# Weight ring of the trunk kernel: low parts placed over the raw weights, loads paced by the matmuls, query columns ordered by the DMAs

A Trainium2 kernel in raw Bass, reviewed for correctness before it was run.

## The reference

~~~python
import jax, jax.numpy as jnp
from jax import lax
import numpy as np
D_MODEL = 1024
BATCH = 1
SEQ = 256
DEPTH = 2
N_META = 16
N_HEADS = 16
N_KV_HEADS = 4
HEAD_DIM = 64
GQA_GROUP = N_HEADS // N_KV_HEADS
WINDOW = 128
BLOCK = 128
FRONT_PAD = (-N_META) % BLOCK
POOL_WINDOWS = (2, 4, 8, 16)
N_POOL_GROUPS = len(POOL_WINDOWS)
POOL_GROUP_DIM = D_MODEL // 8
POOL_DIM = N_POOL_GROUPS * POOL_GROUP_DIM
Q_DIM = N_HEADS * HEAD_DIM
KV_DIM = N_KV_HEADS * HEAD_DIM
IN_COLS = POOL_DIM + Q_DIM + 2 * KV_DIM + 2 * D_MODEL
SPLITS = [POOL_DIM, POOL_DIM + Q_DIM, POOL_DIM + Q_DIM + KV_DIM,
          POOL_DIM + Q_DIM + 2 * KV_DIM, POOL_DIM + Q_DIM + 2 * KV_DIM + D_MODEL]
D_FF = ((8 * D_MODEL // 3 + 127) // 128) * 128
RMS_EPS = 1e-6
NEG_INF = -1e30
FFN1_PRE, FFN1_POST, MIX_PRE, MIX_POST, FFN2_PRE, FFN2_POST = range(6)
kernel_name = "hybrid_pool_swa_gated_macaron"
def rmsnorm(x, g):
    xf = x.astype(jnp.float32)
    y = xf * lax.rsqrt(jnp.mean(xf * xf, axis=-1, keepdims=True) + RMS_EPS)
    return (y * g.astype(jnp.float32)).astype(x.dtype)
def swiglu(x, w_in, w_out):
    gate, up = jnp.split(x @ w_in, 2, axis=-1)
    return (jax.nn.silu(gate) * up) @ w_out
def alibi_slopes():
    m = 2.0 ** (-8.0 * np.arange(1, N_HEADS + 1) / N_HEADS)
    return jnp.asarray(m, dtype=jnp.float32).reshape(N_KV_HEADS, GQA_GROUP)
def pool_mixer(u, w_grp, scale, w_proj):
    B, L, _ = u.shape
    ug = u.reshape(B, L, N_POOL_GROUPS, POOL_GROUP_DIM)
    cs = jnp.cumsum(ug.astype(jnp.float32), axis=1)
    cs = jnp.pad(cs, ((0, 0), (1, 0), (0, 0), (0, 0)))
    t1 = jnp.arange(1, L + 1, dtype=jnp.int32)[:, None]
    win = jnp.asarray(POOL_WINDOWS, dtype=jnp.int32)[None, :]
    lag = jnp.maximum(t1 - win, 0)
    lagged = cs[:, lag, jnp.arange(N_POOL_GROUPS)[None, :], :]
    count = jnp.minimum(t1, win).astype(jnp.float32)
    pooled = (cs[:, 1:] - lagged) / count[None, :, :, None]
    mixed = (pooled - ug.astype(jnp.float32)).astype(u.dtype)
    mixed = jnp.einsum('blgc,gcd->blgd', mixed, w_grp).reshape(B, L, POOL_DIM) * scale
    return mixed @ w_proj
def swa_attention(q, k, v, sinks):
    B, L = q.shape[0], q.shape[1]
    Lp = L + FRONT_PAD
    nb = Lp // BLOCK
    padf = lambda a: jnp.pad(a, ((0, 0), (FRONT_PAD, 0), (0, 0), (0, 0)))
    qb = padf(q).reshape(B, nb, BLOCK, N_KV_HEADS, GQA_GROUP, HEAD_DIM)
    kb = padf(k).reshape(B, nb, BLOCK, N_KV_HEADS, HEAD_DIM)
    vb = padf(v).reshape(B, nb, BLOCK, N_KV_HEADS, HEAD_DIM)
    shift = lambda a: jnp.concatenate([jnp.zeros_like(a[:, :1]), a[:, :-1]], axis=1)
    kk = jnp.concatenate([shift(kb), kb], axis=2)
    vv = jnp.concatenate([shift(vb), vb], axis=2)
    k_meta, v_meta = k[:, :N_META], v[:, :N_META]
    scale = HEAD_DIM ** -0.5
    s_band = jnp.einsum('bnqkgd,bnskd->bnkgqs', qb, kk,
                        preferred_element_type=jnp.float32) * scale
    s_meta = jnp.einsum('bnqkgd,bmkd->bnkgqm', qb, k_meta,
                        preferred_element_type=jnp.float32) * scale
    q_pos = jnp.arange(Lp, dtype=jnp.int32).reshape(nb, BLOCK)
    k_pos = (jnp.arange(nb, dtype=jnp.int32)[:, None] - 1) * BLOCK + jnp.arange(2 * BLOCK, dtype=jnp.int32)[None, :]
    dist = q_pos[:, :, None] - k_pos[:, None, :]
    band_ok = (dist >= 0) & (dist < WINDOW) & (k_pos[:, None, :] >= FRONT_PAD)
    alibi_d = jnp.where(k_pos[:, None, :] >= FRONT_PAD + N_META, dist, 0).astype(jnp.float32)
    slopes = alibi_slopes()
    bias_band = jnp.where(band_ok[:, None, None],
                          -slopes[None, :, :, None, None] * alibi_d[:, None, None],
                          NEG_INF)
    s_band = s_band + bias_band[None]
    meta_pos = FRONT_PAD + jnp.arange(N_META, dtype=jnp.int32)
    meta_ok = (q_pos[:, :, None] - meta_pos[None, None, :]) >= WINDOW
    s_meta = jnp.where(meta_ok[None, :, None, None], s_meta, NEG_INF)
    sink = sinks.astype(jnp.float32).reshape(N_KV_HEADS, GQA_GROUP)[None, None, :, :, None, None]
    sink = jnp.broadcast_to(sink, s_band.shape[:-1] + (1,))
    logits = jnp.concatenate([s_band, s_meta, sink], axis=-1)
    probs = jax.nn.softmax(logits, axis=-1).astype(v.dtype)
    p_band = probs[..., :2 * BLOCK]
    p_meta = probs[..., 2 * BLOCK:2 * BLOCK + N_META]
    out = (jnp.einsum('bnkgqs,bnskd->bnqkgd', p_band, vv)
           + jnp.einsum('bnkgqm,bmkd->bnqkgd', p_meta, v_meta))
    return out.reshape(B, Lp, Q_DIM)[:, FRONT_PAD:]
def setup_inputs(seed: int = 0) -> dict:
    key = jax.random.key(seed)
    ks = jax.random.split(key, 13)
    nrm = lambda k, shape, fan_in: jax.random.normal(k, shape, jnp.float32) * (fan_in ** -0.5)
    x = jax.random.normal(ks[0], (BATCH, SEQ, D_MODEL), jnp.float32)
    meta_tokens = jax.random.normal(ks[1], (N_META, D_MODEL), jnp.float32)
    norm_g = 1.0 + 0.05 * jax.random.normal(ks[2], (DEPTH, 6, D_MODEL), jnp.float32)
    ffn_w_in = nrm(ks[3], (DEPTH, 2, D_MODEL, 2 * D_FF), D_MODEL)
    ffn_w_out = nrm(ks[4], (DEPTH, 2, D_FF, D_MODEL), D_FF)
    w_in = nrm(ks[5], (DEPTH, D_MODEL, IN_COLS), D_MODEL)
    pool_w_grp = nrm(ks[6], (DEPTH, N_POOL_GROUPS, POOL_GROUP_DIM, POOL_GROUP_DIM), POOL_GROUP_DIM)
    pool_scale = 1.0 + 0.05 * jax.random.normal(ks[7], (DEPTH, POOL_DIM), jnp.float32)
    w_pool_proj = nrm(ks[8], (DEPTH, POOL_DIM, D_MODEL), POOL_DIM)
    sinks = 0.5 * jax.random.normal(ks[9], (DEPTH, N_HEADS), jnp.float32)
    w_attn_proj = nrm(ks[10], (DEPTH, Q_DIM, D_MODEL), Q_DIM)
    w_o = nrm(ks[11], (DEPTH, D_MODEL, D_MODEL), D_MODEL)
    return {"x": x, "meta_tokens": meta_tokens, "norm_g": norm_g,
            "ffn_w_in": ffn_w_in, "ffn_w_out": ffn_w_out, "w_in": w_in,
            "pool_w_grp": pool_w_grp, "pool_scale": pool_scale,
            "w_pool_proj": w_pool_proj, "sinks": sinks,
            "w_attn_proj": w_attn_proj, "w_o": w_o}
def reference(x, meta_tokens, norm_g, ffn_w_in, ffn_w_out, w_in, pool_w_grp,
              pool_scale, w_pool_proj, sinks, w_attn_proj, w_o):
    B = x.shape[0]
    meta = jnp.broadcast_to(meta_tokens.astype(x.dtype)[None], (B, N_META, D_MODEL))
    h = jnp.concatenate([meta, x], axis=1)
    L = h.shape[1]
    for l in range(DEPTH):
        g = norm_g[l]
        h = h + 0.5 * rmsnorm(swiglu(rmsnorm(h, g[FFN1_PRE]), ffn_w_in[l, 0], ffn_w_out[l, 0]), g[FFN1_POST])
        hn = rmsnorm(h, g[MIX_PRE])
        u_pool, q, k, v, gate_pool, gate_attn = jnp.split(hn @ w_in[l], SPLITS, axis=-1)
        y_pool = pool_mixer(u_pool, pool_w_grp[l], pool_scale[l], w_pool_proj[l])
        attn = swa_attention(q.reshape(B, L, N_HEADS, HEAD_DIM),
                             k.reshape(B, L, N_KV_HEADS, HEAD_DIM),
                             v.reshape(B, L, N_KV_HEADS, HEAD_DIM), sinks[l])
        y_attn = attn @ w_attn_proj[l]
        merged = jax.nn.sigmoid(gate_pool) * y_pool + jax.nn.sigmoid(gate_attn) * y_attn
        h = h + rmsnorm(merged @ w_o[l], g[MIX_POST])
        h = h + 0.5 * rmsnorm(swiglu(rmsnorm(h, g[FFN2_PRE]), ffn_w_in[l, 1], ffn_w_out[l, 1]), g[FFN2_POST])
    return h[:, N_META:]
_drawn_inputs = setup_inputs
def setup_inputs(seed=0):
    import zlib
    import numpy as np
    out = dict(_drawn_inputs(seed))
    spreads = {}
    factors = {'sinks': 5.523}
    for name, (base, spread) in spreads.items():
        noise = np.random.default_rng([zlib.crc32(name.encode()), seed]).standard_normal(out[name].shape)
        drawn = base * np.exp(spread * noise) if base else spread * noise
        out[name] = __import__('jax').numpy.asarray(drawn.astype(out[name].dtype))
    for name, factor in factors.items():
        out[name] = (out[name] * factor).astype(out[name].dtype)
    return out
~~~

## The kernel before

This version passed the check below.

Parts that the change does not touch are left out, as marked.

~~~python
from contextlib import ExitStack
import numpy as np
import concourse.bass as bass
from concourse import mybir
F32 = mybir.dt.float32
F32R = mybir.dt.float32r
ALU = mybir.AluOpType
ACT = mybir.ActivationFunctionType
AX_X = mybir.AxisListType.X
ds = bass.ds
P = 128
D = 1024
SEQ = 256
META = 16
T = META + SEQ
DEPTH = 2
HEADS, KV_HEADS, DH = 16, 4, 64
WINDOW = 128
POOL_WINDOWS = (2, 4, 8, 16)
GROUPS = len(POOL_WINDOWS)
POOL_DIM = GROUPS * P
Q_DIM = HEADS * DH
KV_DIM = KV_HEADS * DH
FF = ((8 * D // 3 + 127) // 128) * 128
EPS = 1e-6
KD = D // P
KF = FF // P
UW = 2 * P
RING = 4
OUT_K = (6, 5, 6, 5)
OUT_K0 = (0, 6, 11, 17)
B1, B2 = slice(META, META + P), slice(META + P, T)
BAND = T + META + P
FAR = 1e33
PAD = POOL_WINDOWS[-1]
U_FFN_IN = (0, 66)
U_FFN_OUT = (22, 88)
U_K, U_V, U_Q, U_POOL, U_GATE, U_PP, U_AP, U_WO = 38, 39, 40, 44, 46, 54, 58, 62
UNITS = 104
N_IN, N_OUT = FF * 2 // UW, 16
assert N_IN == 22 and sum(OUT_K) == KF and UNITS % RING == 0
T_FFN_IN, T_FFN_OUT = (0, 108), (44, 152)
T_KV, T_Q, T_POOL, T_GATE, T_PP, T_AP, T_WO = 52, 56, 64, 68, 84, 92, 100
TILES = 160
F_FFN_IN, F_FFN_OUT = (0, 54), (22, 76)
F_KV, F_Q, F_POOL, F_GATE, F_PP, F_AP, F_WO = 26, 28, 32, 34, 42, 46, 50
FINISHERS = 80
FFN_LAG = 8
TR0 = FFN_LAG - 4
NORMS = 6
def slopes():
    return [2.0 ** (-8.0 * (h + 1) / HEADS) for h in range(HEADS)]
def head_at(i):
    tile, side = divmod(i, 2)
    group, t = divmod(tile, 4)
    return 8 * group + 4 * side + t
def kv_at(i):
    tile, side = divmod(i, 2)
    return 2 * (tile // 4) + side
def unit_k(u):
    for first in U_FFN_OUT:
        if first <= u < first + N_OUT:
            return OUT_K[(u - first) % 4]
    return GROUPS if U_PP <= u < U_AP else KD
def unit_dmas(u):
    return 2 if U_Q <= u < U_POOL else 4 if U_AP <= u < U_WO else 1
SLOT_DMAS = [sum(unit_dmas(u) for u in range(s, UNITS, RING)) for s in range(RING)]
def landed_at(u, layer, more=0):
    upto = sum(unit_dmas(v) for v in range(u % RING, u + 1, RING))
    return (layer * SLOT_DMAS[u % RING] + upto + more) * 16
def trunk(nc, x, meta_tokens, norm_g, ffn_w_in, ffn_w_out, w_in, pool_w_grp, pool_scale, w_pool_proj,
          sinks, w_attn_proj, w_o, geometry, out):
    with ExitStack() as ctx:
        def sb(name, shape, dt=F32):
            return ctx.enter_context(nc.sbuf_tensor(name, shape, dt))
        def sem(name):
            return ctx.enter_context(nc.semaphore(name))
        raw = sb("raw", [P, RING, KD * UW])
        w_hi = sb("w_hi", [P, RING, KD * UW], F32R)
        w_lo = sb("w_lo", [P, RING, KD * UW], F32R)
        h = sb("h", [P, KD, T])
        x_hi = sb("x_hi", [P, KD, T], F32R)
        x_lo = sb("x_lo", [P, KD, T], F32R)
        y = sb("y", [P, KD, T])
        sq = sb("sq", [P, 2, T])
        acc = sb("acc", [P, T])
        r = sb("r", [P, T])
        tmp = sb("tmp", [P, 2, PAD + T])
        var = sb("var", [P, 4])
        rt = sb("rt", [P, 4])
        half = sb("half", [P, 4])
        ident = sb("ident", [P, P])
        ones = sb("ones", [P, 1])
        g_all = sb("g_all", [P, DEPTH * NORMS * KD + DEPTH * GROUPS])
        g_cur = sb("g_cur", [P, NORMS * KD])
        half_g = sb("half_g", [P, KD])
        g_next = sb("g_next", [P, KD])
        scale_cur = sb("scale_cur", [P, GROUPS])
        sink_all = sb("sink_all", [P, DEPTH * HEADS])
        sink_cur = sb("sink_cur", [P, HEADS])
        geo = sb("geo", [P, BAND + META + GROUPS * PAD])
        distance = geo[:, 0:BAND]
        causal0 = geo[0:META, BAND:BAND + META]
        ramp = geo[:, BAND + META:].rearrange("p (g t) -> p g t", g=GROUPS)
        def sizes(items):
            return sum(-(-int(np.prod(s[1:])) * 4 // 32) * 32 for _, s, _ in items)
        ffn_items = [("hid_hi", [P, KF, T], F32R), ("hid_lo", [P, KF, T], F32R), ("gate_r", [P, 2, T], F32),
                     ("silu", [P, 2, T], F32), ("up_r", [P, 2, T], F32), ("hid_f", [P, 2, T], F32)]
        mix_items = [("kT", [P, 2, T], F32), ("v_tok", [P, 2, KV_DIM], F32), ("v_meta", [META, KV_DIM], F32),
                     ("v_pair", [4 * META, 2, P], F32),
                     ("gates", [P, 2 * KD, T], F32), ("pool_u", [P, GROUPS, PAD + T], F32),
                     ("z_hi", [P, GROUPS, T], F32R),
                     ("z_lo", [P, GROUPS, T], F32R), ("o_hi", [P, KD, T], F32R), ("o_lo", [P, KD, T], F32R),
                     ("s", [P, 3, BAND], F32), ("pT", [P, 2, 3 * P], F32), ("pT_meta", [4 * META, 2, 2 * P], F32),
                     ("s0", [32, HEADS, 32], F32), ("stats0", [META, 4, HEADS], F32),
                     ("stats", [P, 3, 8], F32), ("w_grp", [P, GROUPS, P], F32)]
        arena_bytes = max(sizes(ffn_items), sizes(mix_items))
        arena = sb("arena", [P, arena_bytes // 4])
        base = nc.sbuf_base - arena_bytes
        def place(items):
            at, placed = base, []
            for name, shape, dt in items:
                placed.append(nc.alloc_sbuf_tensor_at(name, shape, dt, offset=at))
                at += sizes([(name, shape, dt)])
            return placed
        hid_hi, hid_lo, gate_r, silu, up_r, hid_f = place(ffn_items)
        (kT, v_tok, v_meta, v_pair, gates, pool_u, z_hi, z_lo, o_hi, o_lo, s_buf, pT, pT_meta, s0, stats0,
# ... lines 128 to 139 left out
        bank = [ctx.enter_context(nc.psum_tensor(f"bank{b}", [P, 512], F32)) for b in range(8)]
# ... lines 141 to 143 left out
        S_SUM, S_BC = 0, 128
        inputs_in = sem("inputs_in")
        second_half_in = sem("second_half_in")
        geo_in = sem("geo_in")
        raw_landed = [sem(f"raw_landed{s}") for s in range(RING)]
        w_grp_in = sem("w_grp_in")
        out_stored = sem("out_stored")
        consts = sem("consts")
        hi_done = sem("hi_done")
        lo_done = sem("lo_done")
        unit_done = sem("unit_done")
        first_done = sem("first_done")
        tile_read = sem("tile_read")
# ... lines 157 to 163 left out
        xhi_ready = sem("xhi_ready")
        xlo_ready = sem("xlo_ready")
        sq_done = sem("sq_done")
        acc_done = sem("acc_done")
        ssq_done = sem("ssq_done")
        var_ready = sem("var_ready")
        rt_ready = sem("rt_ready")
        bcast_done = sem("bcast_done")
        r_ready = sem("r_ready")
        silu_done = sem("silu_done")
        hf_ready = sem("hf_ready")
        hid_hi_ready = sem("hid_hi_ready")
        hid_ready = sem("hid_ready")
        v_spread = sem("v_spread")
        v_turned = sem("v_turned")
        v_ready = sem("v_ready")
        s0_done = sem("s0_done")
        s0_step = sem("s0_step")
        s0_exp = sem("s0_exp")
        score_done = sem("score_done")
        biased = sem("biased")
        row_max = sem("row_max")
        neg_max = sem("neg_max")
        exp_done = sem("exp_done")
        den_ready = sem("den_ready")
        inv_ready = sem("inv_ready")
        p_ready = sem("p_ready")
        pT_done = sem("pT_done")
        pT_ready = sem("pT_ready")
        o_done = sem("o_done")
        ohi_ready = sem("ohi_ready")
        olo_ready = sem("olo_ready")
        tanh_done = sem("tanh_done")
        win_step = sem("win_step")
        win_done = sem("win_done")
        mixed_ready = sem("mixed_ready")
        grp_done = sem("grp_done")
        zhi_ready = sem("zhi_ready")
        zlo_ready = sem("zlo_ready")
        merged = sem("merged")
        final_T = sem("final_T")
        out_ready = sem("out_ready")
        out_late = sem("out_late")
        def split_parts(u, halves=False):
            s, n = u % RING, unit_k(u) * UW
            if not U_Q <= u < U_POOL:
                cuts = (0, n // 2, n) if halves else (0, n)
                return [(raw[:, s, a:b], w_hi[:, s, a:b], w_lo[:, s, a:b]) for a, b in zip(cuts, cuts[1:])]
            from_raw = raw[:, s, :].rearrange("p (k s t c) -> p t k s c", s=2, t=2, c=DH)
            to_hi, to_lo = (w[:, s, :].rearrange("p (k t s c) -> p t k s c", s=2, t=2, c=DH) for w in (w_hi, w_lo))
            return [(from_raw[:, t], to_hi[:, t], to_lo[:, t]) for t in range(2)]
        block = ctx.enter_context(nc.Block())
        WIN_STEPS = sum(g + 2 for g in range(GROUPS))
        @block.sync
        def _(sp):
            sp.dma_start(first_x[:, :, 0:D // 2], x[0, :, 0:D // 2].rearrange("(b p) d -> p b d", b=2)
                         ).then_inc(inputs_in, 16)
            sp.dma_start(first_meta, meta_tokens).then_inc(inputs_in, 16)
            sp.dma_start(first_rows[0:DEPTH * NORMS * KD, :], norm_g.rearrange("l n (k p) -> (l n k) p", p=P)
                         ).then_inc(inputs_in, 16)
            sp.dma_start(first_rows[DEPTH * NORMS * KD:n_rows, :], pool_scale.rearrange("l (g p) -> (l g) p", p=P)
                         ).then_inc(inputs_in, 16)
            sp.dma_start(first_x[:, :, D // 2:D], x[0, :, D // 2:D].rearrange("(b p) d -> p b d", b=2)
                         ).then_inc(second_half_in, 16)
            def slot_free(u, l, more=0):
                sp.wait_ge(lo_done, l * UNITS + u + 1 + more)
            def load(u, src, dst=None):
                s = u % RING
                to = raw[:, s, 0:unit_k(u) * UW].rearrange("p (k c) -> p k c", c=UW) if dst is None else dst
                sp.dma_start(to, src).then_inc(raw_landed[s], 16)
            def ffn_loads(l, f):
                w1 = ffn_w_in[ds(l, 1), f].rearrange("o (k p) n -> p (o k) n", p=P)
                w2 = ffn_w_out[ds(l, 1), f].rearrange("o (k p) n -> p (o k) n", p=P)
                u0 = U_FFN_IN[f]
                for j in range(2):
                    slot_free(u0 + j, l)
                    load(u0 + j, w1[:, :, j * FF:j * FF + UW])
                with sp.Fori(0, N_IN - 5, 4) as i:
                    for j in range(4):
                        slot_free(u0 + 2 + j, l, i)
                        load(u0 + 2 + j, w1[:, :, ds(i * (UW // 2) + (UW * (1 + j // 2) + j % 2 * FF), UW)])
                u0 = U_FFN_OUT[f]
                with sp.Fori(0, N_OUT - 3, 4) as i:
                    for j in range(4):
                        slot_free(u0 + j, l, i)
                        load(u0 + j, w2[:, OUT_K0[j]:OUT_K0[j] + OUT_K[j], ds(i * (UW // 4), UW)])
            with sp.Fori(0, DEPTH) as l:
                ffn_loads(l, 0)
                w = w_in[ds(l, 1)].rearrange("o (k p) n -> p (o k) n", p=P)
                q0, k0 = POOL_DIM, POOL_DIM + Q_DIM
                v0, g0 = k0 + KV_DIM, k0 + 2 * KV_DIM
                for u in range(U_K, U_PP):
                    slot_free(u, l)
                    if u == U_POOL:
                        sp.wait_ge(unit_done, l * UNITS + U_K + RING)
                        sp.dma_start(w_grp[:, :, :], pool_w_grp[ds(l, 1)].rearrange("o g c d -> c (o g) d")
                                     ).then_inc(w_grp_in, 16)
                    if U_Q <= u < U_POOL:
                        c = q0 + (8 * ((u - U_Q) // 2) + 2 * ((u - U_Q) % 2)) * DH
                        to = raw[:, u % RING, :].rearrange("p (k s c) -> p k s c", s=2, c=P)
                        for side in range(2):
                            load(u, w[:, :, c + side * 4 * DH:c + side * 4 * DH + P], to[:, :, side, :])
                    else:
                        c = (k0 if u == U_K else v0 if u == U_V else (u - U_POOL) * UW if u < U_GATE
                             else g0 + (u - U_GATE) * UW)
                        load(u, w[:, :, c:c + UW])
                wp = w_pool_proj[ds(l, 1)].rearrange("o (k p) n -> p (o k) n", p=P)
                for m in range(4):
                    slot_free(U_PP + m, l)
                    load(U_PP + m, wp[:, :, m * UW:(m + 1) * UW])
                wa = w_attn_proj[ds(l, 1)].rearrange("o (g s t f) n -> g s f (o t) n", g=2, s=2, t=4)
                for m in range(4):
                    u = U_AP + m
                    slot_free(u, l)
                    to = raw[:, u % RING, :].rearrange("p (g t c) -> p g t c", g=2, t=4)
                    for g in range(2):
                        for side in range(2):
                            load(u, wa[g, side, :, :, m * UW:(m + 1) * UW], to[side * DH:(side + 1) * DH, g])
                wo = w_o[ds(l, 1)].rearrange("o (k p) n -> p (o k) n", p=P)
                for m in range(4):
                    slot_free(U_WO + m, l)
                    load(U_WO + m, wo[:, :, m * UW:(m + 1) * UW])
                ffn_loads(l, 1)
            for half_d in range(2):
                for b in range(2):
                    if half_d == 1 and b == 1:
                        sp.wait_ge(out_late, 1)
                    else:
                        sp.wait_ge(out_ready, 2 * half_d + b + 1)
                    c = slice(half_d * (D // 2), (half_d + 1) * (D // 2))
                    sp.dma_start(out[0, b * P:(b + 1) * P, c], out_sb[:, b, c]).then_inc(out_stored, 16)
            sp.wait_ge(out_stored, 16 * 4)
        @block.tensor
        def _(pe):
            pe.sem_inc(unit_done, RING)
            pe.sem_inc(ssq_done, 1)
            def weights(u, k, mt):
                s = u % RING
                return [w[:, s, k * UW + mt * P:k * UW + (mt + 1) * P] for w in (w_hi, w_lo)]
            def products(ps, w, a_hi, a_lo, start, stop, t0):
                pe.matmul(ps[:, t0:T], w[0], a_hi[:, t0:T], start=start, stop=False)
                pe.matmul(ps[:, t0:T], w[0], a_lo[:, t0:T], start=False, stop=False)
                return pe.matmul(ps[:, t0:T], w[1], a_hi[:, t0:T], start=False, stop=stop)
            def unit_split(u, l, more=0):
                pe.wait_ge(lo_done, l * UNITS + u + RING + 1 + more)
            def tile_free(t, l, lag, more=0):
                pe.wait_ge(tile_read, l * TILES + t - lag + 1 + TR0 + more)
            def deep_pair(u, l, a_hi, a_lo, operand_ready, extra=None, t=None, t0=0):
                unit_split(u, l)
                unit_split(u + 1, l)
                for k in range(KD):
                    operand_ready(k)
                    for c in range(4):
                        if k == 0 and t is not None:
                            tile_free(t + c, l, 4)
                        if k == KD - 1 and c == 0 and extra is not None:
                            extra()
                        last = products(bank[c], weights(u + c // 2, k, c % 2), a_hi[:, k, :], a_lo[:, k, :],
                                        k == 0, k == KD - 1, t0)
                        if k == KD - 1:
                            last.then_inc(first_done if c % 2 == 0 else unit_done, 1)
            def pair_in_turn(u, l, a_hi, a_lo, operand_ready, extra):
                for c in range(2):
                    unit_split(u + c, l)
                    for k in range(KD):
                        if c == 0:
                            operand_ready(k)
                        elif k == KD - 1:
                            extra()
                        for mt in range(2):
                            last = products(bank[2 * c + mt], weights(u + c, k, mt), a_hi[:, k, :], a_lo[:, k, :],
                                            k == 0, k == KD - 1, 0)
                            if k == KD - 1:
                                last.then_inc(first_done if mt == 0 else unit_done, 1)
            def unit_tile(u, l, mt, b, nk, a_hi, a_lo, t0=0):
                for k in range(nk):
                    last = products(bank[b], weights(u, k, mt), a_hi[:, k, :], a_lo[:, k, :], k == 0, k == nk - 1, t0)
                last.then_inc(first_done if mt == 0 else unit_done, 1)
            def unit(u, l, t, banks, lag, nk, a_hi, a_lo, more=0, more_t=0, t0=0):
                unit_split(u, l, more)
                for mt in range(2):
                    tile_free(t + mt, l, lag, more_t)
                    unit_tile(u, l, mt, banks[mt], nk, a_hi, a_lo, t0)
            def sum_squares(q, l):
                n = l * NORMS + q
                if q % 2 == 1:
                    pe.wait_ge(r_ready, l * 3 + q // 2 + 1)
                for part in range(3):
                    if part == 0:
                        pe.wait_ge(acc_done, (n + 1) * (KD - 3))
                    else:
                        pe.wait_ge(sq_done, (n + 1) * KD + part - 2)
                    src = acc[:, :] if part == 0 else sq[:, part - 1, :]
                    for b in range(3):
                        m = min(P, T - b * P)
# ... lines 359 to 373 left out
            def ffn(f, l, t0=0):
                u0, tile0 = U_FFN_IN[f], T_FFN_IN[f]
                first_pair = (u0, l, x_hi, x_lo, lambda k: x_tile((0, 3 * KD)[f] + k, l), lambda: sum_squares(4 * f, l))
                if f == 0:
                    with pe.If(l < 1):
                        pair_in_turn(*first_pair)
                    with pe.Else():
                        deep_pair(*first_pair)
                else:
                    deep_pair(*first_pair, t0=t0)
                spread_rms(4 * f, l)
# ... lines 385 to 389 left out
                with pe.Fori(0, N_OUT // 8) as i:
                    for u in range(8):
                        pair, j = divmod(u, 4)
                        unit_split(u0 + u, l, i * 8)
                        pe.wait_ge(hid_ready, l * 2 * KF + f * KF + OUT_K0[j] + OUT_K[j])
                        for mt in range(2):
                            if j == 0:
                                tile_free(tile0 + 2 * pair + mt, l, 4, i * 4)
                            for k in range(OUT_K[j]):
                                kk = OUT_K0[j] + k
                                last = products(bank[2 * pair + mt], weights(u0 + u, k, mt), hid_hi[:, kk, :],
                                                hid_lo[:, kk, :], kk == 0, kk == KF - 1, t0)
                            if mt == 0 and j == 3:
                                last.then_inc(first_done, 1)
                        last.then_inc(unit_done, 1)
                sum_squares(4 * f + 1, l)
                keep_warm(WARM_RMS)
# ... lines 407 to 418 left out
            def rows(i):
                return slice((i % 2) * DH, (i % 2) * DH + DH)
            def scores0(l):
                for i in range(HEADS):
# ... lines 423 to 444 left out
            def attend(i, l):
# ... lines 446 to 451 left out
                o = o_bank[rows(i), :]
                c = slice(kv_at(i) * DH, (kv_at(i) + 1) * DH)
                pe.matmul(o[:, 0:META], v_meta[0:META, c], p0T[0:META, i, 0:META], start=True, stop=False,
                          skip_group_check=True)
# ... lines 456 to 463 left out
            def group(g, l):
                pe.wait_ge(mixed_ready, l * GROUPS + g + 1)
                if g == 0:
                    pe.wait_ge(w_grp_in, l * 16 + 16)
                    pe.wait_ge(r_ready, l * 3 + 2)
                else:
                    pe.wait_ge(zlo_ready, l * GROUPS + g)
                pe.matmul(small[:, S_BC:S_BC + T], w_grp[:, g, :], pool_u[:, g, PAD:], start=True, stop=True
                          ).then_inc(grp_done, 1)
            def after_kv(l, t0):
                for n in range(4):
                    unit(U_Q + n, l, T_Q + 2 * n, Q_BANKS[n], (8, 6, 4, 4)[n], KD, x_hi, x_lo, t0=t0)
                    if n == 2:
                        turn_v(l)
                unit(U_POOL, l, T_POOL, (2, 3), 2, KD, x_hi, x_lo)
                scores0(l)
                unit(U_POOL + 1, l, T_POOL + 2, (0, 1), 4, KD, x_hi, x_lo)
                for i in range(HEADS + 3):
                    if i < HEADS:
                        u, mt = U_GATE + i // 2, i % 2
                        if mt == 0:
                            unit_split(u, l)
                        tile_free(T_GATE + i, l, 2)
                        unit_tile(u, l, mt, mt, KD, x_hi, x_lo, t0)
                        scores(i, l)
                    if 2 <= i < HEADS + 2:
# ... lines 490 to 494 left out
                    if i >= HEADS:
                        m = i - HEADS
                        if m == 0:
                            pe.wait_ge(zlo_ready, (l + 1) * GROUPS)
                            pe.wait_ge(biased, (l + 1) * HEADS)
                        unit(U_PP + m, l, T_PP + 2 * m, (2 * (m % 2), 2 * (m % 2) + 1), 2 if m == 0 else 4,
                             GROUPS, z_hi, z_lo, t0=t0)
                unit(U_PP + 3, l, T_PP + 6, (2, 3), 4, GROUPS, z_hi, z_lo, t0=t0)
                pe.wait_ge(olo_ready, (l + 1) * KD)
                for m in range(4):
                    b = 2 * (m % 2)
                    unit(U_AP + m, l, T_AP + 2 * m, (b, b + 1), 4, KD, o_hi, o_lo, t0=t0)
                deep_pair(U_WO, l, x_hi, x_lo, lambda k: x_tile(2 * KD + k, l), t=T_WO, t0=t0)
                for m in range(2, 4):
                    b = 2 * (m % 2)
                    unit(U_WO + m, l, T_WO + 2 * m, (b, b + 1), 4, KD, x_hi, x_lo, t0=t0)
                sum_squares(3, l)
                keep_warm(WARM_RMS)
# ... lines 513 to 544 left out
        def _(act):
            act.sem_inc(silu_done, 2)
            def split_hi(u, l, more=0):
                act.wait_ge(raw_landed[u % RING], landed_at(u, l, more))
                act.wait_ge(unit_done, l * UNITS + u + 1 + (more * 4))
                for w, hi, _ in split_parts(u):
                    last = act.activation(hi, w, ACT.Copy)
                last.then_inc(hi_done, 1)
            def square(n, m, src, ready, at):
                act.wait_ge(ready, at)
                if m < 2:
                    act.wait_ge(ssq_done, n + 1)
                else:
                    act.wait_ge(acc_done, n * (KD - 3) + max(1, m - 2))
                act.activation(sq[:, m % 2, :], src, ACT.Square).then_inc(sq_done, 1)
            def last_square(n, last_bank, used):
                square(n, KD - 1, last_bank[:, 0:T], unit_done, used)
            def x_high(columns, h_before, k):
                act.wait_ge(h_ready, h_before + k + 1)
                act.activation(x_hi[:, k, :], h[:, k, :], ACT.Copy, scale=columns[:, k:k + 1]).then_inc(xhi_ready, 1)
            def pre_norm(n, columns, h_before):
                for k in range(KD):
                    x_high(columns, h_before, k)
                    square(n, k, h[:, k, :], h_ready, h_before + k + 1)
            def silus(f, l, pair, more=0):
                for j in range(2):
                    act.wait_ge(tile_read, l * TILES + T_FFN_IN[f] + 4 * pair + j + 1 + TR0 + more * 4)
                    act.wait_ge(hf_ready, l * 2 * KF + f * KF + 2 * pair + j + 1 + more * 2)
                    act.activation(silu[:, j, :], gate_r[:, j, :], ACT.Silu).then_inc(silu_done, 1)
            def ffn(f, l):
# ... lines 575 to 588 left out
                def out_squares(i):
# ... lines 590 to 592 left out
                    if i == 3:
                        last_square(l * NORMS + 4 * f + 1, bank[3], l * UNITS + u0 + N_OUT + RING)
                for i in range(3):
                    for j in range(4):
# ... lines 597 to 599 left out
                if f == 0:
                    split_hi(U_K, l)
                    split_hi(U_V, l)
                    split_hi(U_Q, l)
                    out_squares(3)
                else:
                    with act.If(l < DEPTH - 1):
                        split_hi(0, l + 1)
# ... lines 608 to 616 left out
            def take_pT(i, l):
# ... lines 618 to 621 left out
                if i % 2 == 1:
                    if i == 1:
                        act.wait_ge(consts, l + 2)
                    for b in range(2):
                        rows, cols = slice(2 * META * b, 2 * META * (b + 1)), slice(P * b, P * (b + 1))
                        last = act.activation(pT_meta[rows, i // 2 % 2, cols], pTm_bank[rows, 0:P], ACT.Copy)
                last.then_inc(pT_ready, 1)
# ... lines 629 to 646 left out
            with act.Fori(0, DEPTH) as l:
# ... lines 648 to 693 left out
                square(l * NORMS + 3, 6, y[:, 6, :], tile_read, l * TILES + T_WO + 6 + 1 + TR0)
                last_square(l * NORMS + 3, bank[3], l * UNITS + U_WO + 4 + RING)
                pre_norm(l * NORMS + 4, g_cur[:, 4 * KD:5 * KD], l * 3 * KD + 2 * KD)
                ffn(1, l)
# ... lines 698 to 704 left out
        def _(dve):
            dve.sem_inc(lo_done, RING)
            dve.sem_inc(tile_read, TR0)
            def split_lo(u, l, more=0):
                dve.wait_ge(hi_done, l * UNITS + u + 1 + more)
                for w, hi, lo in split_parts(u):
                    last = dve.tensor_tensor(lo, w, hi.bitcast(F32), ALU.subtract)
                last.then_inc(lo_done, 1)
            def split_lo_between(u, l, between):
                dve.wait_ge(hi_done, l * UNITS + u + 1)
                (w, hi, lo), (w2, hi2, lo2) = split_parts(u, halves=True)
                dve.tensor_tensor(lo, w, hi.bitcast(F32), ALU.subtract)
                between()
                dve.tensor_tensor(lo2, w2, hi2.bitcast(F32), ALU.subtract).then_inc(lo_done, 1)
            def tile_done(u, fin, l, mt, more_u=0, more_f=0):
                if mt == 0:
                    dve.wait_ge(first_done, l * FINISHERS + fin + 1 + more_f)
                else:
                    dve.wait_ge(unit_done, l * UNITS + u + RING + 1 + more_u)
            def layer_columns(l):
                dve.wait_ge(geo_in, 32)
# ... lines 726 to 730 left out
                for g in range(2):
                    dve.tensor_copy(sink_cur[:, 8 * g:8 * g + 8].rearrange("p (t s) -> p s t", s=2),
                                           sink_all[:, ds(l * HEADS + 8 * g, 8)].rearrange("p (s t) -> p s t", s=2))
                dve.tensor_scalar(half_g[:, :], g_all[:, ds(l * (NORMS * KD) + (NORMS - 1) * KD, KD)], 0.5, None, ALU.mult)
                dve.tensor_copy(g_next[:, :], g_all[:, ds(l * (NORMS * KD) + NORMS * KD, KD)]).then_inc(layer_consts, 1)
                dve.wait_ge(layer_consts, l + 2)
# ... lines 737 to 742 left out
            def take_rms(q, l):
                dve.wait_ge(bcast_done, l * NORMS + q + 1)
                dve.tensor_copy(r[:, :], small[:, S_BC:S_BC + T]).then_inc(r_ready, 1)
                dve.wait_ge(r_ready, l * 3 + q // 2 + 1)
            def x_low(at, columns, k):
                dve.wait_ge(xhi_ready, at + k + 1)
                dve.scalar_tensor_tensor(out=x_lo[:, k, :], in0=h[:, k, :], scalar=columns[:, k:k + 1],
                                         in1=x_hi[:, k, :].bitcast(F32), op0=ALU.mult, op1=ALU.subtract
                                         ).then_inc(xlo_ready, 1)
            def last_update(l):
                dve.wait_ge(bcast_done, l * NORMS + NORMS)
                for k in range(KD):
# ... lines 755 to 757 left out
                    if k % 2 == 1:
                        dve.wait_ge(t_ready, l * 3 * KD + 2 * KD + k + 1)
                        dve.tensor_tensor(h[:, k, META:T], h[:, k, META:T], y[:, k, META:T], ALU.add
                                          ).then_inc(odd_h_ready, 1)
            def boundary(n, l, at, columns):
                def normed(k):
                    dve.scalar_tensor_tensor(out=tmp[:, k % 2, 0:T], in0=y[:, k, :],
# ... lines 765 to 769 left out
                for k in range(KD):
                    dve.wait_ge(t_ready, l * 3 * KD + n * KD + k + 1)
                    dve.scalar_tensor_tensor(out=h[:, k, :], in0=tmp[:, k % 2, 0:T], scalar=1.0 if n == 1 else 0.5,
                                             in1=h[:, k, :], op0=ALU.mult, op1=ALU.add).then_inc(h_ready, 1)
                    if k >= 2:
                        x_low(at, columns, k - 1)
                    if k + 1 < KD:
                        normed(k + 1)
                    if k == 0:
                        x_low(at, columns, 0)
                x_low(at, columns, KD - 1)
            def take_gate(f, l, unit, mp=0):
                for j in range(2):
# ... lines 783 to 790 left out
            def ffn(f, l):
# ... lines 792 to 796 left out
                with dve.Fori(0, 4) as i:
                    for j in range(4):
                        (take_up if j % 2 == 0 else take_gate)(f, l, 1 + j, i * 2)
                        split_lo(u0 + 5 + j, l, i * 4)
                for j in range(18, 22):
                    (take_up if j % 2 == 0 else take_gate)(f, l, j - 1, 0)
                    split_lo(u0 + j + 3, l)
                take_up(f, l, 21, 0)
# ... lines 805 to 816 left out
                if f == 0:
# ... lines 818 to 820 left out
                    mean_square(1, l)
                    split_lo_between(U_Q, l, lambda: boundary(0, l, l * 4 * KD + KD, g_cur[:, 2 * KD:3 * KD]))
                else:
                    with dve.If(l < DEPTH - 1):
                        split_lo(0, l + 1)
# ... lines 826 to 830 left out
                    with dve.Else():
                        last_update(l)
            def take(u, fin, l, banks, how, last_square=None):
                for j in range(2):
                    tile_done(u, fin, l, j)
                    if j == 1 and last_square is not None:
                        dve.wait_ge(sq_done, last_square)
                    how(j, bank[banks[j]][:, 0:T]).then_inc(tile_read, 1)
            def spread_v(l):
                dve.wait_ge(tile_read, l * TILES + T_KV + 4 + TR0)
                dve.wait_ge(consts, l + 2)
                for side in range(2):
                    rows = slice(side * DH, (side + 1) * DH)
                    for b in range(2):
                        c = (2 * b + side) * META
                        last = dve.tensor_copy(vT_pair[rows, :, c:c + META], vT[rows, :, 0:META])
                last.then_inc(v_spread, 1)
            def take_q(n, l):
                take(U_Q + n, F_Q + n, l, Q_BANKS[n], lambda j, ps: dve.scalar_tensor_tensor(
                    out=qT[:, 2 * n + j, :], in0=ps, scalar=DH ** -0.5, in1=r[:, :], op0=ALU.mult, op1=ALU.mult))
            def take_pool(n, l):
                take(U_POOL + n, F_POOL + n, l, (2 - 2 * n, 3 - 2 * n), lambda j, ps: dve.tensor_tensor(
                    pool_u[:, 2 * n + j, PAD:], ps, r[:, :], ALU.mult))
            def take_gate_tile(m, l):
# ... lines 855 to 860 left out
            def softmax0_shift(l):
                dve.wait_ge(s0_done, l + 1)
                dve.wait_ge(consts, l + 2)
                for side in range(2):
                    ps = (o_bank, small)[side][0:META, 0:HEADS // 2 * META].rearrange("p (c k) -> p c k", k=META)
                    last = dve.tensor_tensor(s0[0:META, side::2, 0:META], ps,
                                             causal0.unsqueeze(1).to_broadcast([META, HEADS // 2, META]), ALU.add)
                step0(1, l, last)
# ... lines 869 to 916 left out
            def take_z(g, l):
                dve.wait_ge(grp_done, l * GROUPS + g + 1)
                ps = small[:, S_BC:S_BC + T]
                dve.tensor_scalar(z_hi[:, g, :], ps, scale_cur[:, g:g + 1], None, ALU.mult).then_inc(zhi_ready, 1)
                dve.wait_ge(zhi_ready, l * GROUPS + g + 1)
                dve.scalar_tensor_tensor(out=z_lo[:, g, :], in0=ps, scalar=scale_cur[:, g:g + 1],
                                         in1=z_hi[:, g, :].bitcast(F32), op0=ALU.mult, op1=ALU.subtract
                                         ).then_inc(zlo_ready, 1)
            def gated(first_gate, n, u, fin, l):
                b = 2 * (n % 2)
                dve.wait_ge(tanh_done, l * 2 * KD + first_gate + 2 * n + 2)
                def how(j, ps):
                    g = gates[:, first_gate + 2 * n + j, :]
                    return dve.scalar_tensor_tensor(out=g, in0=g, scalar=1.0, in1=ps, op0=ALU.add, op1=ALU.mult)
                take(u, fin, l, (b, b + 1), how)
            def merge_lo(m, l):
# ... lines 933 to 1112 left out
Q_BANKS = ((4, 5), (0, 1), (2, 3), (0, 1))
WARM_RMS, WARM_X = 5, 8
WINDOW_STEPS = (0, 2, 4, 6)
MIX_STEPS = (1, 3, 5, 7)
GROUP_STEPS = (3, 5, 7, 9)
S0_STEPS, S0_SHIFTED = 10, 5
def geometry_table():
# ... lines 1120 to 1128 left out
    parts.append(np.tile(np.concatenate([w / np.minimum(t, w) for w in POOL_WINDOWS])[None], (P, 1)))
    return np.concatenate(parts, axis=1).astype(np.float32)
_INS = ["x", "meta_tokens", "norm_g", "ffn_w_in", "ffn_w_out", "w_in", "pool_w_grp", "pool_scale",
        "w_pool_proj", "sinks", "w_attn_proj", "w_o"]
def kernel(**inputs):
# ... lines 1134 to 1137 left out
    for name in _INS + ["geometry"]:
        a = geometry_table() if name == "geometry" else np.ascontiguousarray(inputs[name])
        arrays[f"in_{name}"] = a
        args.append(nc.dram_tensor(f"in_{name}", a.shape, F32, kind="ExternalInput").ap())
    args.append(nc.dram_tensor("out_h", (1, SEQ, D), F32, kind="ExternalOutput").ap())
# ... lines 1143 to 1146 left out
~~~

## The change

The change removes the separate low-part buffer. `raw` becomes four per-slot tensors, and `w_lo[s]` is placed at the same address as `raw[s]`, so the VectorE subtraction turns the raw weights into their low parts in place and 32 KiB per partition is freed. Because the matmuls now read those bytes, the loader waits for `unit_done` instead of `lo_done` before it refills a slot. The head reordering of the query units moves from the split into four DMAs per unit, which makes every part of a split contiguous.

~~~diff
--- before.py
+++ after.py
@@ -62,9 +62,9 @@
         if first <= u < first + N_OUT:
             return OUT_K[(u - first) % 4]
     return GROUPS if U_PP <= u < U_AP else KD
 def unit_dmas(u):
-    return 2 if U_Q <= u < U_POOL else 4 if U_AP <= u < U_WO else 1
+    return 4 if U_Q <= u < U_POOL or U_AP <= u < U_WO else 1
 SLOT_DMAS = [sum(unit_dmas(u) for u in range(s, UNITS, RING)) for s in range(RING)]
 def landed_at(u, layer, more=0):
     upto = sum(unit_dmas(v) for v in range(u % RING, u + 1, RING))
     return (layer * SLOT_DMAS[u % RING] + upto + more) * 16
@@ -74,11 +74,12 @@
         def sb(name, shape, dt=F32):
             return ctx.enter_context(nc.sbuf_tensor(name, shape, dt))
         def sem(name):
             return ctx.enter_context(nc.semaphore(name))
-        raw = sb("raw", [P, RING, KD * UW])
+        raw = [sb(f"raw{s}", [P, KD * UW]) for s in range(RING)]
+        w_lo = [nc.alloc_sbuf_tensor_at(f"w_lo{s}", [P, KD * UW], F32R, offset=nc.sbuf_base - (RING - s) * KD * UW * 4)
+                for s in range(RING)]
         w_hi = sb("w_hi", [P, RING, KD * UW], F32R)
-        w_lo = sb("w_lo", [P, RING, KD * UW], F32R)
         h = sb("h", [P, KD, T])
         x_hi = sb("x_hi", [P, KD, T], F32R)
         x_lo = sb("x_lo", [P, KD, T], F32R)
         y = sb("y", [P, KD, T])
@@ -205,14 +206,10 @@
         out_ready = sem("out_ready")
         out_late = sem("out_late")
         def split_parts(u, halves=False):
             s, n = u % RING, unit_k(u) * UW
-            if not U_Q <= u < U_POOL:
-                cuts = (0, n // 2, n) if halves else (0, n)
-                return [(raw[:, s, a:b], w_hi[:, s, a:b], w_lo[:, s, a:b]) for a, b in zip(cuts, cuts[1:])]
-            from_raw = raw[:, s, :].rearrange("p (k s t c) -> p t k s c", s=2, t=2, c=DH)
-            to_hi, to_lo = (w[:, s, :].rearrange("p (k t s c) -> p t k s c", s=2, t=2, c=DH) for w in (w_hi, w_lo))
-            return [(from_raw[:, t], to_hi[:, t], to_lo[:, t]) for t in range(2)]
+            cuts = (0, n // 2, n) if halves else (0, n)
+            return [(raw[s][:, a:b], w_hi[:, s, a:b], w_lo[s][:, a:b]) for a, b in zip(cuts, cuts[1:])]
         block = ctx.enter_context(nc.Block())
         WIN_STEPS = sum(g + 2 for g in range(GROUPS))
         @block.sync
         def _(sp):
@@ -225,12 +222,12 @@
                          ).then_inc(inputs_in, 16)
             sp.dma_start(first_x[:, :, D // 2:D], x[0, :, D // 2:D].rearrange("(b p) d -> p b d", b=2)
                          ).then_inc(second_half_in, 16)
             def slot_free(u, l, more=0):
-                sp.wait_ge(lo_done, l * UNITS + u + 1 + more)
+                sp.wait_ge(unit_done, l * UNITS + u + 1 + more)
             def load(u, src, dst=None):
                 s = u % RING
-                to = raw[:, s, 0:unit_k(u) * UW].rearrange("p (k c) -> p k c", c=UW) if dst is None else dst
+                to = raw[s][:, 0:unit_k(u) * UW].rearrange("p (k c) -> p k c", c=UW) if dst is None else dst
                 sp.dma_start(to, src).then_inc(raw_landed[s], 16)
             def ffn_loads(l, f):
                 w1 = ffn_w_in[ds(l, 1), f].rearrange("o (k p) n -> p (o k) n", p=P)
                 w2 = ffn_w_out[ds(l, 1), f].rearrange("o (k p) n -> p (o k) n", p=P)
@@ -259,11 +256,13 @@
                         sp.dma_start(w_grp[:, :, :], pool_w_grp[ds(l, 1)].rearrange("o g c d -> c (o g) d")
                                      ).then_inc(w_grp_in, 16)
                     if U_Q <= u < U_POOL:
                         c = q0 + (8 * ((u - U_Q) // 2) + 2 * ((u - U_Q) % 2)) * DH
-                        to = raw[:, u % RING, :].rearrange("p (k s c) -> p k s c", s=2, c=P)
-                        for side in range(2):
-                            load(u, w[:, :, c + side * 4 * DH:c + side * 4 * DH + P], to[:, :, side, :])
+                        to = raw[u % RING][:, :].rearrange("p (k t s c) -> p k t s c", s=2, t=2, c=DH)
+                        for t in range(2):
+                            for side in range(2):
+                                at = c + (side * 4 + t) * DH
+                                load(u, w[:, :, at:at + DH], to[:, :, t, side, :])
                     else:
                         c = (k0 if u == U_K else v0 if u == U_V else (u - U_POOL) * UW if u < U_GATE
                              else g0 + (u - U_GATE) * UW)
                         load(u, w[:, :, c:c + UW])
@@ -274,9 +273,9 @@
                 wa = w_attn_proj[ds(l, 1)].rearrange("o (g s t f) n -> g s f (o t) n", g=2, s=2, t=4)
                 for m in range(4):
                     u = U_AP + m
                     slot_free(u, l)
-                    to = raw[:, u % RING, :].rearrange("p (g t c) -> p g t c", g=2, t=4)
+                    to = raw[u % RING][:, :].rearrange("p (g t c) -> p g t c", g=2, t=4)
                     for g in range(2):
                         for side in range(2):
                             load(u, wa[g, side, :, :, m * UW:(m + 1) * UW], to[side * DH:(side + 1) * DH, g])
                 wo = w_o[ds(l, 1)].rearrange("o (k p) n -> p (o k) n", p=P)
@@ -298,9 +297,10 @@
             pe.sem_inc(unit_done, RING)
             pe.sem_inc(ssq_done, 1)
             def weights(u, k, mt):
                 s = u % RING
-                return [w[:, s, k * UW + mt * P:k * UW + (mt + 1) * P] for w in (w_hi, w_lo)]
+                c = slice(k * UW + mt * P, k * UW + (mt + 1) * P)
+                return [w_hi[:, s, c], w_lo[s][:, c]]
             def products(ps, w, a_hi, a_lo, start, stop, t0):
                 pe.matmul(ps[:, t0:T], w[0], a_hi[:, t0:T], start=start, stop=False)
                 pe.matmul(ps[:, t0:T], w[0], a_lo[:, t0:T], start=False, stop=False)
                 return pe.matmul(ps[:, t0:T], w[1], a_hi[:, t0:T], start=False, stop=stop)
~~~

## The check

The check is the build for the chip, then a run in the instruction-level simulator with its race detector on. The run must end, and the outputs must be finite and agree with the reference within bounds. The ways it can end:

A. it passes
B. a data race: two accesses to the same memory (SBUF, PSUM or DRAM) that nothing orders, a PSUM bank conflict among them
C. a semaphore race: a wait that different increments can meet, or an increment or clear that is not ordered with a wait and can change what the wait sees
D. deadlock or hang: instructions wait on each other for ever, whether the build finds the cycle, the simulator stops, or the run times out
E. NaN or inf turns up in an output or on the way
F. wrong values: finite, but they differ from the reference by more than the check allows
G. a read of memory that was never written or still holds another tile's data, or an access out of bounds
H. the build refuses the kernel: no space, an operand or instruction that the hardware rules do not allow, or a check of the builder such as low-precision accumulation
I. the chip stops the program with an error

## The review, before the run

**Placement.** Each raw tensor holds 2048 × 4 = 8192 bytes. After the four allocations `nc.sbuf_base` is B+32768. `nc.sbuf_base - (RING - s) * KD * UW * 4` therefore gives B, B+8192, B+16384 and B+24576, exactly `raw[0..3]`. This relies on `alloc_sbuf_tensor_at` leaving `sbuf_base` alone, since it is reread on each pass. An explicit offset suggests that it does. The arena already lays F32 and F32R tensors over a live tensor this way.

**In-place subtraction.** `dve.tensor_tensor(lo, w, hi.bitcast(F32), ALU.subtract)` now has output and first input at identical addresses, element for element. The Trainium skill's VectorE page gives `tensor_tensor` no two-port mode, and the overlap is exact rather than shifted. Values are bitwise as before.

**ACT reads raw, then DVE overwrites it.** `split_lo` waits for `hi_done` at `l * UNITS + u + 1`, and that increment is on the last activation of the unit. In `split_lo_between`, the first half is overwritten only after the same wait. Safe.

**PE reads w_lo, then a DMA overwrites it.** `unit_done` starts at 4. Unit u−4 of the stream brings it to `l * UNITS + u + 1`, the value `slot_free` waits for. In the FFN loops `i` steps by 4 and counts units, so `more` needs no factor. Input trips 0, 4, 8, 12, 16 cover units 2 to 21; output trips 0, 4, 8, 12 cover 16 units.

The increment sits on the unit's last product, which itself reads `w[1]`. In `deep_pair`, c=1 at the last k finishes unit u and c=3 finishes u+1, so no later product reads a released slot. The Trainium skill's TensorE page says matmuls complete in program order. `w_hi` already depended on this.

**ACT and DVE against the next DMA.** SP no longer waits on `lo_done`, but the chain is complete: ACT to `hi_done` to DVE to `lo_done` to PE (`unit_split`) to `unit_done` to SP. After the opening input loads, SP's other transfers use their own waits. `w_grp` waits on `unit_done`, and the stores wait on `out_ready` or `out_late`.

**Deadlock.** `split_hi(u)` already waited for `unit_done` at the value that now gates the load. PE takes units in load order and holds at most two open, in `deep_pair`. Four loads start on the initial `sem_inc(unit_done, RING)`. The `w_grp` wait, unit_done ≥ 42 in the layer, is already met by `slot_free(44)`. The change costs prefetch but adds no cycle.

**Landing counts.** Query units 40–43 take 4 DMAs, one such unit per slot. Units 58–61 also take 4, one per slot. Each slot counts 24 + 4 + 4 = 32 DMAs per layer, and `unit_dmas`, `SLOT_DMAS` and `landed_at` all follow. The wait is for the full multiple of 16 that the Trainium skill's DMA page requires. A slot's next DMAs start only after the previous unit finished, so they cannot satisfy its earlier wait.

**Query layout.** The old raw order was (k, s, t, c), turned into (k, t, s, c) by the split. The new DMAs write `to[:, :, t, side, :]` from column `c + (side * 4 + t) * DH`, the same mapping. Both sides are [128, 8, 64], and the four DMAs cover all 2048 columns, so nothing unwritten is read.

**Shapes.** `halves=True` still yields two parts for `U_Q`. The 4-k and 5/6-k units read only `unit_k(u) * UW` columns. The attention-projection loads keep their views. SBUF use falls.

**Least trust.** The load gate is the place to doubt, because `slot_free` now protects three readers through one semaphore; the count and the chain above close it. What remains is unseen code: an omitted line indexing `raw` or `w_lo` as a 3-D tensor would stop the build.

Chances: A 91%, B 3%, C 1%, D 1%, E 0.5%, F 1.5%, G 0.5%, H 1%, I 0.5%.
Forecast: A

## The result

The version passed the check. It also gave the right result on a Trainium2 chip.

## An earlier try

An earlier version of this change read memory that it had not written, or went out of bounds:

~~~text
RuntimeError: Attempt to read data for sbuf tensor raw (id: 6) accessed memory that's potentially conflicting with
  - w_lo_49 (line 79, 
~~~

From that version to this one:

~~~diff
--- before.py
+++ after.py
@@ -57,32 +57,33 @@
 def kv_at(i):
     tile, side = divmod(i, 2)
     return 2 * (tile // 4) + side
 def unit_k(u):
     for first in U_FFN_OUT:
         if first <= u < first + N_OUT:
             return OUT_K[(u - first) % 4]
     return GROUPS if U_PP <= u < U_AP else KD
 def unit_dmas(u):
-    return 2 if U_Q <= u < U_POOL else 4 if U_AP <= u < U_WO else 1
+    return 4 if U_Q <= u < U_POOL or U_AP <= u < U_WO else 1
 SLOT_DMAS = [sum(unit_dmas(u) for u in range(s, UNITS, RING)) for s in range(RING)]
 def landed_at(u, layer, more=0):
     upto = sum(unit_dmas(v) for v in range(u % RING, u + 1, RING))
     return (layer * SLOT_DMAS[u % RING] + upto + more) * 16
 def trunk(nc, x, meta_tokens, norm_g, ffn_w_in, ffn_w_out, w_in, pool_w_grp, pool_scale, w_pool_proj,
           sinks, w_attn_proj, w_o, geometry, out):
     with ExitStack() as ctx:
         def sb(name, shape, dt=F32):
             return ctx.enter_context(nc.sbuf_tensor(name, shape, dt))
         def sem(name):
             return ctx.enter_context(nc.semaphore(name))
-        raw = sb("raw", [P, RING, KD * UW])
-        w_lo = nc.alloc_sbuf_tensor_at("w_lo", [P, RING, KD * UW], F32R, offset=nc.sbuf_base - RING * KD * UW * 4)
+        raw = [sb(f"raw{s}", [P, KD * UW]) for s in range(RING)]
+        w_lo = [nc.alloc_sbuf_tensor_at(f"w_lo{s}", [P, KD * UW], F32R, offset=nc.sbuf_base - (RING - s) * KD * UW * 4)
+                for s in range(RING)]
         w_hi = sb("w_hi", [P, RING, KD * UW], F32R)
         h = sb("h", [P, KD, T])
         x_hi = sb("x_hi", [P, KD, T], F32R)
         x_lo = sb("x_lo", [P, KD, T], F32R)
         y = sb("y", [P, KD, T])
         sq = sb("sq", [P, 2, T])
         acc = sb("acc", [P, T])
         r = sb("r", [P, T])
         tmp = sb("tmp", [P, 2, PAD + T])
@@ -200,42 +201,38 @@
         grp_done = sem("grp_done")
         zhi_ready = sem("zhi_ready")
         zlo_ready = sem("zlo_ready")
         merged = sem("merged")
         final_T = sem("final_T")
         out_ready = sem("out_ready")
         out_late = sem("out_late")
         def split_parts(u, halves=False):
             s, n = u % RING, unit_k(u) * UW
-            if not U_Q <= u < U_POOL:
-                cuts = (0, n // 2, n) if halves else (0, n)
-                return [(raw[:, s, a:b], w_hi[:, s, a:b], w_lo[:, s, a:b]) for a, b in zip(cuts, cuts[1:])]
-            from_raw = raw[:, s, :].rearrange("p (k s t c) -> p t k s c", s=2, t=2, c=DH)
-            to_hi, to_lo = (w[:, s, :].rearrange("p (k t s c) -> p t k s c", s=2, t=2, c=DH) for w in (w_hi, w_lo))
-            return [(from_raw[:, t], to_hi[:, t], to_lo[:, t]) for t in range(2)]
+            cuts = (0, n // 2, n) if halves else (0, n)
+            return [(raw[s][:, a:b], w_hi[:, s, a:b], w_lo[s][:, a:b]) for a, b in zip(cuts, cuts[1:])]
         block = ctx.enter_context(nc.Block())
         WIN_STEPS = sum(g + 2 for g in range(GROUPS))
         @block.sync
         def _(sp):
             sp.dma_start(first_x[:, :, 0:D // 2], x[0, :, 0:D // 2].rearrange("(b p) d -> p b d", b=2)
                          ).then_inc(inputs_in, 16)
             sp.dma_start(first_meta, meta_tokens).then_inc(inputs_in, 16)
             sp.dma_start(first_rows[0:DEPTH * NORMS * KD, :], norm_g.rearrange("l n (k p) -> (l n k) p", p=P)
                          ).then_inc(inputs_in, 16)
             sp.dma_start(first_rows[DEPTH * NORMS * KD:n_rows, :], pool_scale.rearrange("l (g p) -> (l g) p", p=P)
                          ).then_inc(inputs_in, 16)
             sp.dma_start(first_x[:, :, D // 2:D], x[0, :, D // 2:D].rearrange("(b p) d -> p b d", b=2)
                          ).then_inc(second_half_in, 16)
             def slot_free(u, l, more=0):
                 sp.wait_ge(unit_done, l * UNITS + u + 1 + more)
             def load(u, src, dst=None):
                 s = u % RING
-                to = raw[:, s, 0:unit_k(u) * UW].rearrange("p (k c) -> p k c", c=UW) if dst is None else dst
+                to = raw[s][:, 0:unit_k(u) * UW].rearrange("p (k c) -> p k c", c=UW) if dst is None else dst
                 sp.dma_start(to, src).then_inc(raw_landed[s], 16)
             def ffn_loads(l, f):
                 w1 = ffn_w_in[ds(l, 1), f].rearrange("o (k p) n -> p (o k) n", p=P)
                 w2 = ffn_w_out[ds(l, 1), f].rearrange("o (k p) n -> p (o k) n", p=P)
                 u0 = U_FFN_IN[f]
                 for j in range(2):
                     slot_free(u0 + j, l)
                     load(u0 + j, w1[:, :, j * FF:j * FF + UW])
                 with sp.Fori(0, N_IN - 5, 4) as i:
@@ -254,34 +251,36 @@
                 v0, g0 = k0 + KV_DIM, k0 + 2 * KV_DIM
                 for u in range(U_K, U_PP):
                     slot_free(u, l)
                     if u == U_POOL:
                         sp.wait_ge(unit_done, l * UNITS + U_K + RING)
                         sp.dma_start(w_grp[:, :, :], pool_w_grp[ds(l, 1)].rearrange("o g c d -> c (o g) d")
                                      ).then_inc(w_grp_in, 16)
                     if U_Q <= u < U_POOL:
                         c = q0 + (8 * ((u - U_Q) // 2) + 2 * ((u - U_Q) % 2)) * DH
-                        to = raw[:, u % RING, :].rearrange("p (k s c) -> p k s c", s=2, c=P)
-                        for side in range(2):
-                            load(u, w[:, :, c + side * 4 * DH:c + side * 4 * DH + P], to[:, :, side, :])
+                        to = raw[u % RING][:, :].rearrange("p (k t s c) -> p k t s c", s=2, t=2, c=DH)
+                        for t in range(2):
+                            for side in range(2):
+                                at = c + (side * 4 + t) * DH
+                                load(u, w[:, :, at:at + DH], to[:, :, t, side, :])
                     else:
                         c = (k0 if u == U_K else v0 if u == U_V else (u - U_POOL) * UW if u < U_GATE
                              else g0 + (u - U_GATE) * UW)
                         load(u, w[:, :, c:c + UW])
                 wp = w_pool_proj[ds(l, 1)].rearrange("o (k p) n -> p (o k) n", p=P)
                 for m in range(4):
                     slot_free(U_PP + m, l)
                     load(U_PP + m, wp[:, :, m * UW:(m + 1) * UW])
                 wa = w_attn_proj[ds(l, 1)].rearrange("o (g s t f) n -> g s f (o t) n", g=2, s=2, t=4)
                 for m in range(4):
                     u = U_AP + m
                     slot_free(u, l)
-                    to = raw[:, u % RING, :].rearrange("p (g t c) -> p g t c", g=2, t=4)
+                    to = raw[u % RING][:, :].rearrange("p (g t c) -> p g t c", g=2, t=4)
                     for g in range(2):
                         for side in range(2):
                             load(u, wa[g, side, :, :, m * UW:(m + 1) * UW], to[side * DH:(side + 1) * DH, g])
                 wo = w_o[ds(l, 1)].rearrange("o (k p) n -> p (o k) n", p=P)
                 for m in range(4):
                     slot_free(U_WO + m, l)
                     load(U_WO + m, wo[:, :, m * UW:(m + 1) * UW])
                 ffn_loads(l, 1)
             for half_d in range(2):
@@ -293,19 +292,20 @@
                     c = slice(half_d * (D // 2), (half_d + 1) * (D // 2))
                     sp.dma_start(out[0, b * P:(b + 1) * P, c], out_sb[:, b, c]).then_inc(out_stored, 16)
             sp.wait_ge(out_stored, 16 * 4)
         @block.tensor
         def _(pe):
             pe.sem_inc(unit_done, RING)
             pe.sem_inc(ssq_done, 1)
             def weights(u, k, mt):
                 s = u % RING
-                return [w[:, s, k * UW + mt * P:k * UW + (mt + 1) * P] for w in (w_hi, w_lo)]
+                c = slice(k * UW + mt * P, k * UW + (mt + 1) * P)
+                return [w_hi[:, s, c], w_lo[s][:, c]]
             def products(ps, w, a_hi, a_lo, start, stop, t0):
                 pe.matmul(ps[:, t0:T], w[0], a_hi[:, t0:T], start=start, stop=False)
                 pe.matmul(ps[:, t0:T], w[0], a_lo[:, t0:T], start=False, stop=False)
                 return pe.matmul(ps[:, t0:T], w[1], a_hi[:, t0:T], start=False, stop=stop)
             def unit_split(u, l, more=0):
                 pe.wait_ge(lo_done, l * UNITS + u + RING + 1 + more)
             def tile_free(t, l, lag, more=0):
                 pe.wait_ge(tile_read, l * TILES + t - lag + 1 + TR0 + more)
             def deep_pair(u, l, a_hi, a_lo, operand_ready, extra=None, t=None, t0=0):
~~~

## Which parts matter

Each of these was run through the same check:

- the change without its part at lines 66 to 66 (from `return 2 if U_Q <= u < U_POOL else 4 if U_AP <= u < U_WO else 1`) of the kernel before: read memory that it had not written, or went out of bounds ("RuntimeError: Attempt to read data for sbuf tensor raw0 (id: 6) accessed memory that's potentially conflicting with /   - w_lo0_49 (line 79, ")
- the change without its part at lines 78 to 80 (from `raw = sb("raw", [P, RING, KD * UW])`) of the kernel before: was refused by the build ("AssertionError: in_.size() = 262144, out.size() = 8192 in_.shape = (128, 8, 256), out.shape = (4, 8, 256) /   line 213, in trunk: @block.sync /   line 247, in _: ffn_loads(l, 0)")

## Why

**In-place subtraction.** `offset=nc.sbuf_base - (RING - s) * KD * UW * 4` puts `w_lo[s]` on `raw[s]`. The line `dve.tensor_tensor(lo, w, hi.bitcast(F32), ALU.subtract)` is safe only if no raw element is overwritten before its last read. The new `split_parts` uses one slice `a:b` for all three operands, so each low part lands on the raw element it came from. ACT has finished reading by then, because DVE waits for `hi_done`, which is on the unit's last activation.

**Where the query order is made.** The old split read raw as (k s t c) and wrote the low part as (k t s c). Number the four 64-column pieces of each k from 0 to 3.

- Part t=0 reads raw pieces 0 and 2 and writes low pieces 0 and 1.
- Part t=1 then reads raw pieces 1 and 3, and piece 1 already holds low parts.

With separate buffers this was harmless; over shared bytes it destroys weights. The earlier try kept this permutation, and its `w_lo` already lay over `raw`. It stopped on a read of `raw` "potentially conflicting with" `w_lo_49`, which fits. The passing version makes the order with `to[:, :, t, side, :]` in the DMA.

**Landing counts.** A query unit now has four DMAs. Slot 0 holds units 0, 4, …, 36 before unit 40, which is ten DMAs. The right wait in layer 0 is (10 + 4) · 16 = 224; the old `unit_dmas` gives 192. Without that part the wait lets ACT read `raw0` with a load outstanding, while some bytes still belong to `w_lo0`. That run stopped on exactly that pair of names.

**Slot reuse.** PE reads `w_lo[s]`, so the refill must follow the matmuls. `sp.wait_ge(unit_done, l * UNITS + u + 1 + more)` starts from the 4 of `pe.sem_inc(unit_done, RING)`, so it means that unit u−4 is finished. The increment is on the unit's last product, which itself reads `w[1]`. ACT and DVE are covered by the chain `hi_done`, `lo_done`, `unit_split`, `unit_done`. Keeping the old wait on `lo_done` would let a DMA overwrite low parts that PE still needs (not run).

**No cycle.** `split_hi` already waited for the same `unit_done` value, so the split of a unit gains no new dependence on PE's progress from the later load.

**Consistent shapes.** The run that kept the old three-dimensional `raw` with the new indexing was refused with `out.shape = (4, 8, 256)`: `raw[s]` then indexes partitions. It shows that the allocation and its uses must change together. It does not test a single aliased tensor.

**Not settled.** The earlier try differs in two ways, the single tensor and the permutation, and its message names no unit. One fact speaks against whole-tensor bookkeeping as the cause. `split_lo_between` at `U_Q` writes the first half of `w_lo[0]` and then reads the second half of `raw[0]`, and the check accepted it. A single aliased tensor with the new DMA order was not run, nor were per-slot tensors with the old permutation.

## On a chip

A simulator pass leaves open whether VectorE on silicon subtracts safely with its output on its own first input, and whether the later refills cost time. The reported right result on a Trainium2 chip answers the first for this kernel in the run reported; nothing shown gives timing. The simulator's refusal of reads is tied to tensor names in its messages, and nothing shown says that a chip would report such a read.

## The review in hindsight

The forecast was right. The deciding steps were the operands "at identical addresses, element for element", the count of 32 DMAs per slot and layer, and the chain through `unit_done` that protects the shared bytes.

There is one real gap. Under "Query layout" the review found the new DMAs to be "the same mapping" as the old split and checked their shapes and coverage. It did not say that the old permutation could not stay once `w_lo` lay over `raw`, although the two rearrange strings show part t=0 overwriting a piece that part t=1 reads.

For two named tensors sharing live bytes the review pointed to the arena as a precedent, under "Placement". It did not say when the simulator refuses a read there, though its low chance for G was borne out. Both the earlier try and the run with the old `unit_dmas` stopped on such a refusal. "Nothing unwritten is read" was true, but it rested on the count checked one paragraph before, and the review did not join the two.

## What to carry to other kernels

When a result is placed over its own source, check that every instruction writes exactly the elements it reads, and that no later part reads what an earlier part wrote; a permutation that was harmless between two buffers is not harmless in place. When a load is cut into more DMAs, recompute every landing wait with numbers: here the old count let a reader in while bytes still belonged to the aliased tensor. Move the refill wait to the last reader of the shared bytes, check that every other access to them is ordered before that reader, and change an allocation's shape together with every line that indexes it.
